# A change to a kernel

A Trainium2 kernel in raw Bass. Each change is traced through the code before it is run; then its result is given, and at the end why.

## The inputs

From the reference program:

~~~python
D_MODEL = 1024
BATCH = 1
SEQ = 256
DEPTH = 1
F32 = jnp.float32
RMS_EPS = 1e-6
N_ATTN_HEADS = 8
ATTN_HEAD_DIM = 64
ATTN_W = N_ATTN_HEADS * ATTN_HEAD_DIM
IDX_HEADS = 16
IDX_DIM = 32
IDX_Q = IDX_HEADS * IDX_DIM
TOPK_MAX = 256
Q_BLOCK = 64
N_BUCKETS = 32
MAX_DISTANCE = 128
RWKV_HEADS = 8
RWKV_HEAD = 64
RWKV_W = RWKV_HEADS * RWKV_HEAD
DECAY_LORA = 64
ICLR_LORA = 64
GATE_LORA = 128
RWKV_IN = 3 * RWKV_W + DECAY_LORA + ICLR_LORA + GATE_LORA
GN_EPS = 64e-5
RWKV_START = 3 * ATTN_W + IDX_Q + IDX_DIM + IDX_HEADS
N_IN = RWKV_START + RWKV_IN + 2 * D_MODEL
IN_SPLITS = (ATTN_W, 2 * ATTN_W, 3 * ATTN_W, 3 * ATTN_W + IDX_Q,
             3 * ATTN_W + IDX_Q + IDX_DIM, RWKV_START,
             RWKV_START + RWKV_IN, RWKV_START + RWKV_IN + D_MODEL)
RWKV_SPLITS = (RWKV_W, 2 * RWKV_W, 3 * RWKV_W, 3 * RWKV_W + DECAY_LORA,
               3 * RWKV_W + DECAY_LORA + ICLR_LORA)
N_EXPERTS = 64
N_GROUPS = 8
TOPK_GROUPS = 4
MOE_TOPK = 8
EXPERT_FF = 256
def setup_inputs(seed=0):
    out = dict(first_inputs(seed))
    for name, value in second_inputs(seed + 1).items():
        if name != "x":
            out[name + "_2"] = value
    return out
def setup_inputs(seed=0):
    import zlib
    import numpy as np
    out = dict(_drawn_inputs(seed))
    spreads = {}
    factors = {'k_k': 5.738,
     'k_a': 5.149,
     'lnx_g': 5.054,
     'lnx_b': 5.701,
     'ev_norm_2': 2.919,
     'diff_lq1_2': 8.0,
     'diff_subln_2': 5.138,
     'mla_g_cq_2': 8.0,
     'mla_g_ckv_2': 8.0,
     'od_norm_2': 6.136,
     'xa_norm_2': 8.0,
     'xa_mem_norm_2': 8.0,
     'final_norm_2': 2.819}
    for name, (base, spread) in spreads.items():
        noise = np.random.default_rng([zlib.crc32(name.encode()), seed]).standard_normal(out[name].shape)
        drawn = base * np.exp(spread * noise) if base else spread * noise
        out[name] = jnp.asarray(drawn.astype(out[name].dtype))
    for name, factor in factors.items():
        out[name] = (out[name] * factor).astype(out[name].dtype)
    return out
~~~

## The kernel

This version passes the check below. Parts that the changes do not touch are left out, as marked.

~~~python
import math
from contextlib import ExitStack
import numpy as np
import concourse.bass as bass
from concourse import mybir
F32 = mybir.dt.float32
FR = mybir.dt.float32r
I32 = mybir.dt.int32
ACT = mybir.ActivationFunctionType
ALU = mybir.AluOpType
AX = mybir.AxisListType
P = 128
S = 256
TT = S // P
D = 1024
DC = D // P
DH = 64
QH = 8
# ... lines 19 to 21 left out
C = 64
NC = S // C
NE = 64
FF = 256
EC = FF // P
CAP = 64
NOVF = (S * 8 - 1) // CAP
NBLK = NE + NOVF
GRP = 8
RING = 8
# ... lines 32 to 37 left out
COLS = (("tshift_mu", 14), ("decay_w0", 4), ("iclr_a0", 4), ("k_k", 4), ("k_a", 4), ("r_k", 4),
        ("lnx_g", 4), ("lnx_b", 4), ("diff_subln_2", 1), ("mla_g_cq_2", 2), ("mla_g_ckv_2", 1))
COL = {}
_at = 0
for _name, _rows in COLS:
    COL[_name] = _at
    _at += _rows
NCOL = _at
# ... lines 46 to 68 left out
    pair = np.stack([(s[:, None] < s[None, :]), (s[:, None] <= s[None, :])], 1)
# ... lines 70 to 81 left out
    bucket = np.where(dist < 16, dist, np.minimum(large, 31))
# ... lines 83 to 92 left out
class Stage:
# ... lines 94 to 105 left out
    def sbuf(self, name, shape, dtype=F32):
        return self.ctx.enter_context(self.nc.sbuf_tensor(f"{self.name}_{name}", shape, dtype))
    def sem(self, name):
        sem = self.ctx.enter_context(self.nc.semaphore(f"{self.name}_{name}"))
        self.sems.append(sem)
        return sem
    def block(self):
        return self.nc.Block()
class Chain:
    def __init__(self, eng, sem):
        self.eng, self.sem, self.n = eng, sem, 0
    def step(self, ins):
        self.n += 1
        ins.then_inc(self.sem, 1)
        self.eng.wait_ge(self.sem, self.n)
        return ins
class Weights:
    def __init__(self, nc, ctx):
        self.slots = ctx.enter_context(nc.sbuf_tensor("weight_ring", [P, RING, SLOT], F32))
        self.landed = [ctx.enter_context(nc.semaphore(f"weights_landed_{i}")) for i in range(RING)]
        self.filled = ctx.enter_context(nc.semaphore("banks_filled"))
        self.n_filled = 0
        self.done_at = {}
        self.items = []
        self.index = {}
        self.issued = 0
        self.chosen = self.chosen_ready = None
        self.chosen_seen = False
    def plan(self, stage, key, source, chunks, cols):
        self.index[key] = len(self.items)
        self.items.append((stage, source, chunks, cols))
    def view(self, key):
        n = self.index[key]
        _, _, chunks, cols = self.items[n]
        return self.slots[:, n % RING, 0:chunks * cols].rearrange("p (c n) -> p c n", c=chunks)
    def arrived(self, pe, key):
        n = self.index[key]
        pe.wait_ge(self.landed[n % RING], 16 * (n // RING + 1))
    def load(self, sp, n):
        _, source, chunks, cols = self.items[n]
        if n >= RING:
            sp.wait_ge(self.filled, self.done_at[n - RING])
        dst = self.slots[:, n % RING, 0:chunks * cols].rearrange("p (c n) -> p c n", c=chunks)
# ... lines 149 to 157 left out
        else:
            sp.dma_start(dst, source).then_inc(self.landed[n % RING], 16)
class Hybrid:
    def __init__(self, nc, dram, out):
        self.nc, self.dram, self.out = nc, dram, out
        self.ctx = ExitStack()
        self.layer, self.scan, self.mixing = ExitStack(), ExitStack(), ExitStack()
        self.psum = self.ctx.enter_context(nc.psum_tensor("psum", [P, 8, 512], F32))
        self.w = Weights(nc, self.ctx)
        self.fetched = [self.ctx.enter_context(nc.semaphore(f"rows_{i}_fetched")) for i in range(8)]
        self.plan_weights()
    def keep(self, name, shape, within=None, side="left"):
        t = (within or self.ctx).enter_context(self.nc.sbuf_tensor(name, shape, F32, side=side))
        return t
    def plan_weights(self):
        d, w = self.dram, self.w
        def wide(stage, name, src, rows_by_chunk, c0, ncols, step=None):
            rows = src.shape[0]
            nk = rows // P
            step = step or SLOT // nk
            how = "(c p) n -> p c n" if rows_by_chunk else "(p c) n -> p c n"
            for i in range(0, ncols, step):
# ... lines 180 to 188 stand in the diff
        wide("z", "w_v", z, False, W_V, 512)
        wide("z", "w_iq", z, False, W_IQ, 512)
        wide("dsa", "w_ga", z, False, W_GA, D)
        wide("dsa", "w_gr", z, False, W_GR, D)
        wide("mix", "w_attn_br", d["w_attn_br"][0], True, 0, D)
        wide("mix", "w_rwkv_br", d["w_rwkv_br"][0], True, 0, D)
        wide("out", "w_out", d["w_out"][0], True, 0, D)
        wide("router", "router_w", d["router_w"][0], False, 0, NE)
# ... lines 197 to 225 left out
    def weight_loads(self, block, name):
# ... lines 227 to 233 left out
        def _(sp):
            w = self.w
            while w.issued < len(w.items) and (w.issued < RING or w.items[w.issued - RING][0] in done):
                w.load(sp, w.issued)
                w.issued += 1
    finished = frozenset()
    def products(self, name, units):
# ... lines 241 to 247 left out
        operand = units[-1].get("operand")
# ... lines 249 to 252 left out
        with Stage(nc, name) as st:
# ... lines 254 to 290 left out
            with nc.Block() as block:
# ... lines 292 to 314 left out
                def drains(eng, who):
                    chain = Chain(eng, steps[who])
                    upto = splits(eng, who)
                    if first_split < len(items):
                        for i, (a, b) in enumerate(parts):
                            if who == "act":
                                nc.scalar.activation(oh[:, a:b], operand[:, a:b], ACT.Copy).then_inc(op_high, 1)
                            else:
                                eng.wait_ge(op_high, i + 1)
# ... lines 324 to 326 left out
                    for i, u in enumerate(units):
                        upto(u["item"] + 1)
                        if u["engine"] == who:
                            eng.wait_ge(filled, base + i + 1)
                            if u["order"] > 1:
                                eng.wait_ge(drained[who], u["order"] - 1)
                            u["drain"](eng, self.psum[:, i % BANKS, :], chain).then_inc(drained[who], 1)
                @block.scalar
                def _(act):
                    drains(act, "act")
# ... lines 337 to 344 stand in the diff
        self.ident = K("identity", [P, P])
        self.blockones = K("head_block_ones", [P, P])
# ... lines 347 to 439 stand in the diff
            g = st.sbuf("gain", [P, D])
            y = st.sbuf("normed", [P, TT, D]) if normed is None else normed
            done = tokens if tokens is not None else y
            stat = st.sbuf("stat", [P, 8])
            landed, stored = st.sem("gain_landed"), st.sem("stored")
            half_sum, summed, rooted, ready, turned = (st.sem(s) for s in ("half_summed", "summed", "rooted", "ready", "turned"))
            drained, steps = {"act": st.sem("drained_by_act"), "dve": st.sem("drained_by_dve")}, st.sem("dve_steps")
            with nc.Block() as block:
                self.weight_loads(block, name)
                def drain(eng, who, copy):
                    for b in range(0 if who == "dve" else 1, 4, 2):
                        eng.wait_ge(turned, b + 1)
                        copy(dst[:, 2 * b:2 * b + 2, :],
                             self.psum[:, b, :].rearrange("p (c s) -> p c s", c=2)).then_inc(drained[who], 1)
                    eng.wait_ge(drained[who], 2)
                @block.scalar
                def _(act):
                    act.dma_start(g[:], gain_dram.partition_broadcast(P)).then_inc(landed, 16)
                    nc.scalar.activation(y[:, 1, :], x[:, 1, :], ACT.Square, accum_out=stat[:, 1:2]).then_inc(half_sum, 1)
                    nc.scalar.activation(stat[:, 7:8], self.ident[:, 0:1], ACT.Sqrt)
                    act.wait_ge(summed, 1)
                    nc.scalar.activation(stat[:, 2:4], stat[:, 0:2], ACT.Sqrt).then_inc(rooted, 1)
# ... lines 462 to 504 left out
        nc, ps = self.nc, self.psum
# ... lines 506 to 524 left out
                def _(act):
                    act.dma_start(g[:], gain_dram.rearrange("(p c) -> p c", p=P)).then_inc(landed, 16)
                    nc.scalar.activation(sq[:, 1, :], x[:, 1, :], ACT.Square, accum_out=stat[:, 1:2]).then_inc(half_sum, 1)
                    nc.scalar.activation(stat[:, 7:8], self.ident[:, 0:1], ACT.Sqrt)
                    act.wait_ge(summed, 1)
                    nc.scalar.activation(stat[:, 2:4], stat[:, 0:2], ACT.Sqrt).then_inc(rooted, 1)
# ... lines 531 to 551 left out
    def to_features(self, key, item_chunks, actT, nk, m0, dst, engine, first=True, last=True, func=None, cols=P):
        nc = self.nc
        def mms(bank, wv, xT):
            return [(bank[0:cols, j * S:(j + 1) * S],
                     [(wv[:, k, m * cols:(m + 1) * cols], xT[:, k, :]) for k in range(nk)])
                    for j, m in enumerate(m0)]
        def drain(eng, bank, chain):
            src = bank[0:cols, 0:len(m0) * S].rearrange("p (c s) -> p c s", c=len(m0))
            if engine == "act":
                return nc.scalar.activation(dst, src, func or ACT.Copy)
            return nc.vector.tensor_copy(dst, src)
        return dict(key=key, operand=actT, mms=mms, engine=engine, drain=drain, first=first, last=last)
    def to_tokens(self, key, actT, nk, c0, ncols, dst, engine, first=True, last=True):
        nc = self.nc
        def mms(bank, wv, xT):
            return [(bank[:, t * 256:t * 256 + ncols],
                     [(xT[:, k, t * P:(t + 1) * P], wv[:, k, c0:c0 + ncols]) for k in range(nk)])
                    for t in range(TT)]
        def drain(eng, bank, chain):
            src = bank.rearrange("p (t n) -> p t n", t=TT)[:, :, 0:ncols]
            if engine == "act":
                return nc.scalar.activation(dst, src, ACT.Copy)
            return nc.vector.tensor_copy(dst, src)
        return dict(key=key, operand=actT, mms=mms, engine=engine, drain=drain, first=first, last=last)
# ... lines 576 to 587 left out
        u.append(dict(key=("w_ikw", 0), mms=mms_ik, engine="dve", drain=drain_ik, last=False))
        u.append(self.to_tokens(("w_ikw", 0), self.hT, DC, ID, IH, self.iw[:, :, :], "dve", first=False))
        for nm, dst in (("w_q", self.qT), ("w_k", self.kT)):
# ... lines 591 to 597 left out
    def rwkv(self):
        nc = self.nc
        with ExitStack() as keep, ExitStack() as projected:
# ... lines 601 to 604 left out
            def T(name, shape):
                return keep.enter_context(nc.sbuf_tensor("rw_" + name, shape, F32))
            SC = [P, 4, S]
            gate, bonus, A, R, V, yT = (T(n, SC) for n in ("gate", "bonus", "A", "R", "V", "yT"))
            BK = T("BK", [P, 2, 4, S])
            B, K = BK[:, 0], BK[:, 1]
# ... lines 611 to 616 stand in the diff
                src = (A, B, K, R)[i]
                return odd[:, (0, 2, 3, 1)[i], h // 2, t0:t1] if h % 2 else src[0:DH, h // 2, t0:t1]
            self.rwkv_chunks(half, B, K, V, BK, odd, pall, gate, bonus, yT)
    def rwkv_prepare(self, z, gate, bonus, A, B, K, R, V, odd, pend, pall):
        nc, col = self.nc, self.column
        SC = [P, 4, S]
        with Stage(nc, "rwprep") as st:
            decay, iclr = st.sbuf("sig_decay", SC), st.sbuf("iclr", SC)
            cum, t1 = st.sbuf("cum", SC), st.sbuf("t1", SC)
# ... lines 626 to 637 stand in the diff
                        dst = z[:, c, 1:S + 1]
                        last = v.scalar_tensor_tensor(out=dst, in0=t1[:, c % 4, :], scalar=col("tshift_mu", c),
# ... lines 640 to 646 left out
                    dve.wait_ge(act_go, 2)
# ... lines 648 to 654 left out
                    dve.wait_ge(act_go, 3)
# ... lines 656 to 660 left out
                        last = v.scalar_tensor_tensor(out=t1[:, c, :], in0=z[:, c, 1:S + 1], scalar=col("r_k", c),
                                                      in1=K[:, c, :], op0=ALU.mult, op1=ALU.mult)
                        last.then_inc(to_pe, 1) if c == 3 else ch.step(last)
                    dve.wait_ge(act_go, 6)
# ... lines 665 to 677 left out
                def _(pe):
                    ps = self.psum
                    def lora(lo, hi, w0, src_chunk, b0, src=None):
                        for m in range(4):
                            rhs = z[lo:hi, src_chunk, 1:S + 1]
                            mm = nc.tensor.matmul(ps[:, b0 + m // 2, (m % 2) * S:(m % 2 + 1) * S],
# ... lines 684 to 689 stand in the diff
                    lora(0, P, 1024, 13, 4)
                    pe.wait_ge(to_pe, 1)
                    for c in range(4):
# ... lines 693 to 703 stand in the diff
                    chs = 0
                    act.wait_ge(dve_go, 1)
# ... lines 706 to 708 left out
                    for m in range(4):
                        i1 = a.activation(decay[:, m, :], self.psum[:, m // 2, (m % 2) * S:(m % 2 + 1) * S],
                                          ACT.Sigmoid, bias=col("decay_w0", m))
                    i1.then_inc(act_go, 1)
# ... lines 713 to 716 left out
                    i1.then_inc(act_go, 1)
                    act.wait_ge(pe_go, 3)
                    for b in range(2):
                        a.activation(gate[:, 2 * b:2 * b + 2, :],
                                     self.psum[:, 4 + b, :].rearrange("p (c s) -> p c s", c=2), ACT.Copy)
                    act.wait_ge(pe_go, 4)
                    for b in range(2):
                        i1 = a.activation(t1[:, 2 * b:2 * b + 2, :],
                                          self.psum[:, 6 + b, :].rearrange("p (c s) -> p c s", c=2), ACT.Sqrt)
                    i1.then_inc(act_go, 1)
                    act.wait_ge(dve_go, 2)
# ... lines 728 to 738 stand in the diff
        with Stage(nc, "rwchunk") as st:
            tok, pairs = st.sbuf("tokens", [P, 3, 2, W]), st.sbuf("pairs", [P, 3, 2, W])
# ... lines 741 to 743 left out
            ps = self.psum
            filled, act_done, steps = st.sem("filled"), st.sem("act_done"), st.sem("dve_steps")
# ... lines 746 to 753 left out
            order, count = [], {"act": 0, "dve": 0}
# ... lines 755 to 777 left out
                def _(act):
                    for j, (kind, i, q) in enumerate(jobs):
                        if kind != "pair":
                            act.wait_ge(filled, j + 1)
                            dst = tok[:, i, q, :] if kind == "tok" else LT[:, q, i * 512:(i + 1) * 512]
                            nc.scalar.activation(dst, ps[:, j % 8, :], ACT.Copy).then_inc(act_done, 1)
# ... lines 784 to 877 left out
            with Stage(nc, "rwseq") as s2:
# ... lines 879 to 883 left out
                with nc.Block() as block:
# ... lines 885 to 948 left out
                    def _(act):
                        for n in range(NC):
# ... lines 951 to 953 left out
                            nc.scalar.activation(Y[:, n % 2, :], ps[0:C, 3 + 4 * (n % 2), :], ACT.Copy).then_inc(act_d, 1)
                            act.wait_ge(act_d, n + 1)
                            yv = Y[:, n % 2, :].rearrange("p (c two s) -> p c two s", two=2, s=C)
                            act.dma_start(yT[0:DH, :, n * C:(n + 1) * C], yv[:, :, 0, :]).then_inc(moved[n % 2], 16)
# ... lines 958 to 965 stand in the diff
                pe2, dve2, act2, st2 = s2.sem("pe2"), s2.sem("dve2"), s2.sem("act2"), s2.sem("steps2")
                @block.tensor
                def _(pe):
                    for c in range(4):
# ... lines 970 to 980 stand in the diff
                    dve.wait_ge(pe2, 1)
                    for b in range(2):
# ... lines 983 to 986 left out
                    v.tensor_tensor(sq[:], yT[:], yT[:], ALU.mult).then_inc(dve2, 1)
# ... lines 988 to 998 left out
                    ch.step(v.tensor_tensor(yT[:], yT[:], bonus[:], ALU.add))
# ... lines 1000 to 1007 stand in the diff
        with Stage(nc, name) as st:
# ... lines 1009 to 1012 left out
            scored, maxed, exped, normed, turned, copied, valued, stored = (st.sem(x) for x in (
                "scored", "maxed", "exped", "normed", "turned", "copied", "valued", "stored"))
            steps = st.sem("dve_steps")
# ... lines 1016 to 1062 left out
                                    ch.step(v.scalar_tensor_tensor(out=dst, in0=src, scalar=scale, in1=units[i]["bias"],
                                                                   op0=ALU.mult, op1=ALU.add))
# ... lines 1065 to 1103 left out
        nc, ps = self.nc, self.psum
        L = lambda n, s: self.keep(n, s, self.mixing)
        self.attnT = L("attn_out", [P, 4, S])
        rows = nc.dram_tensor("bias_rows", [QH, 2 * S], F32).ap()
# ... lines 1108 to 1206 left out
        units = []
# ... lines 1208 to 1213 left out
                        def drain(eng, bank, chain, m=m, gate=gate, key=key):
                            b = bank.rearrange("p (c s) -> p c s", c=2)
                            t = tmp[:].rearrange("p (c s) -> p c s", c=2)
                            if key == "w_attn_br":
                                return nc.vector.tensor_tensor(self.hT[:, m:m + 2, :], b, gate[:, m:m + 2, :], ALU.mult)
                            chain.step(nc.vector.tensor_tensor(t, b, gate[:, m:m + 2, :], ALU.mult))
                            return nc.vector.tensor_tensor(self.hT[:, m:m + 2, :], self.hT[:, m:m + 2, :], t, ALU.add)
# ... lines 1221 to 1225 left out
    def residual(self, name, key, srcT, nk, c0, gate=None):
# ... lines 1227 to 1243 left out
    def moe(self):
        nc, ps, w, d = self.nc, self.psum, self.w, self.dram
        NG, EG = 8, NE // 8
        with Stage(nc, "moe") as st:
# ... lines 1248 to 1310 left out
            with nc.Block() as block:
# ... lines 1312 to 1576 left out
                def _(pool):
# ... lines 1578 to 1580 left out
                    for n in range(16):
# ... lines 1582 to 1584 left out
                        pool.indirect_dma_start(self.fetch_buffer(xg, n), None, rows,
                                                bass.IndirectOffsetOnAxis(ap=row[:, t, k:k + 1], axis=0)).then_inc(fetched[n % 8], 16)
    def fetch_buffer(self, xg, n):
        return xg[:].rearrange("p b c n -> p (b c n)")[:, n % 8 * D:(n % 8 + 1) * D]
    def first_row(self, s):
# ... lines 1590 to 1605 stand in the diff
        self.mixing.close()
        self.moe()
    def mod_row(self, i):
        return self.mod[:, i * D:(i + 1) * D]
    def unit(self, key, groups, dst, src_view, engine, first=True, last=True, scale=None, func=None):
        nc = self.nc
        def drain(eng, bank, chain):
            if engine == "act":
                return nc.scalar.activation(dst, src_view(bank), func or ACT.Copy, scale=scale or 1.0)
            if scale is not None:
                return nc.vector.tensor_scalar(dst, src_view(bank), scale, None, ALU.mult)
            return nc.vector.tensor_copy(dst, src_view(bank))
        return dict(key=key, mms=lambda bank, wv, _: groups(bank, wv), engine=engine, drain=drain, first=first, last=last)
# ... lines 1619 to 1627 left out
    def inverse_root(self, dve, ch, act_sem, wait_at, ms, root, tmp):
        v = self.nc.vector
        dve.wait_ge(act_sem, wait_at)
        ch.step(v.reciprocal(root, root))
        ch.step(v.tensor_tensor(tmp, root, root, ALU.mult))
        ch.step(v.tensor_tensor(tmp, tmp, ms, ALU.mult))
        ch.step(v.tensor_scalar(tmp, tmp, -0.5, 1.5, ALU.mult, ALU.add))
        ch.step(v.tensor_tensor(root, root, tmp, ALU.mult))
    def even_mixer(self):
        nc, ps, d = self.nc, self.psum, self.dram
# ... lines 1638 to 1650 left out
                def _(act):
                    loads = [(chunk[:], d["c_chunk"]), (dist[:], d["c_dist"]), (rope[:], d["c_rope"]),
                             (self.mem[:], d["mem_2"][0].rearrange("(t p) n -> p t n", p=P))]
                    for i, name in enumerate(("diff_lq1_2", "diff_lk1_2", "diff_lq2_2", "diff_lk2_2")):
                        loads.append((lv[:, i, :], d[name][0].partition_broadcast(P)))
                    for dst, src in loads:
                        act.dma_start(dst, src).then_inc(early, 16)
# ... lines 1658 to 1677 left out
                    def _(act):
                        act.wait_ge(summed, 1)
                        nc.scalar.activation(lam[:, 2:4], lam[:, 0:2], ACT.Exp).then_inc(rooted, 1)
                        nc.scalar.activation(stat[:, 1, :], stat[:, 0, :], ACT.Sqrt).then_inc(rooted, 1)
# ... lines 1682 to 1760 left out
                    def _(pe):
                        for t in range(TT):
                            pe.wait_ge(r3, t + 1)
                            for h in range(4):
                                o = (h % 2) * S + t * P
                                mm = nc.tensor.transpose(ps[0:DH, h // 2, o:o + P], out[:, t, h, :], self.ident[:, :])
                        mm.then_inc(t3, 1)
# ... lines 1768 to 1783 left out
                steps, summed, rooted, ready, turned = (st.sem(x) for x in ("steps", "summed", "rooted", "ready", "turned"))
# ... lines 1785 to 1788 left out
                    def _(act):
                        act.wait_ge(summed, 1)
                        nc.scalar.activation(stat[:, 1, :], stat[:, 0, :], ACT.Sqrt).then_inc(rooted, 1)
# ... lines 1792 to 1804 left out
                    def _(pe):
                        pe.wait_ge(ready, 1)
                        for h in range(4):
                            for t in range(TT):
                                o = (h % 2) * S + t * P
                                mm = nc.tensor.transpose(ps[:, h // 2, o:o + P], od[:, t, h * P:(h + 1) * P], self.ident[:, :])
                        mm.then_inc(turned, 1)
# ... lines 1812 to 1823 left out
        nc, ps = self.nc, self.psum
# ... lines 1825 to 1971 left out
    def mlp(self, i):
        nc, ps, w = self.nc, self.psum, self.w
        NG = 16
        with Stage(nc, f"mlps{i}") as st:
# ... lines 1976 to 1980 left out
                def drain(eng, bank, chain, g=g):
                    h = hid[:, 2 * g:2 * g + 2, :]
                    chain.step(nc.scalar.activation(h, bank.rearrange("p (c s) -> p c s", c=2), ACT.Relu))
                    return nc.scalar.activation(h, h, ACT.Square)
# ... lines 1985 to 1994 left out
            with nc.Block() as block:
                self.weight_loads(block, f"mlpd{i}")
                @block.tensor
                def _(pe):
                    for g in range(NG):
                        key, b = (("mlp_w2", i), g), g % 2
                        if g == 0:
                            w.arrived(pe, key)
                            steps = [(hid[:, 0:2, :], w.view(key))]
                        else:
                            pe.wait_ge(low_made, 2 * g)
                            steps = [(hh[:, b], wh[:, b]), (hh[:, b], wl[:, b]), (hl[:, b], wh[:, b])]
                        for t in range(TT):
                            for c in range(2):
                                for s, (a, x) in enumerate(steps):
                                    for half in range(2):
                                        mm = nc.tensor.matmul(ps[:, 2 * t + half, :], a[:, c, t * P:(t + 1) * P],
                                                              x[:, c, half * 512:(half + 1) * 512], start=(g == 0 and c == 0),
                                                              stop=(g == NG - 1 and c == 1 and s == len(steps) - 1),
                                                              skip_group_check=True)
                        mm.then_inc(w.filled, 1)
                @block.scalar
                def _(act):
                    for g in range(1, NG):
                        w.arrived(act, (("mlp_w2", i), g))
                        if g >= 3:
                            act.wait_ge(w.filled, base + g - 1)
                        nc.scalar.activation(wh[:, g % 2], w.view((("mlp_w2", i), g)), ACT.Copy).then_inc(high_made, 1)
                        nc.scalar.activation(hh[:, g % 2], hid[:, 2 * g:2 * g + 2, :], ACT.Copy).then_inc(high_made, 1)
                @block.vector
                def _(dve):
# ... lines 2026 to 2033 left out
                    dve.wait_ge(w.filled, base + NG)
                    for t in range(TT):
                        for half in range(2):
                            x = self.x[:, t, half * 512:(half + 1) * 512]
                            nc.vector.tensor_tensor(x, x, ps[:, 2 * t + half, :], ALU.add).then_inc(added, 1)
# ... lines 2039 to 2045 stand in the diff
        self.mem = self.keep("memory", [P, TT, D])
# ... lines 2047 to 2058 left out
def kernel(**inputs):
# ... lines 2060 to 2062 left out
    arrays, dram = {}, {}
    for name, a in list(inputs.items()) + list(shape_constants().items()):
        a = np.ascontiguousarray(a)
        arrays[f"in_{name}"] = a
        dram[name] = nc.dram_tensor(f"in_{name}", a.shape, mybir.dt.from_np(a.dtype), kind="ExternalInput").ap()
# ... lines 2068 to 2071 left out
~~~

## The check

Each version is built for the chip and then run in the instruction-level simulator with its race detector on. The run must end, and the outputs must be finite and agree with the reference within bounds. A version can fail by a data race, a semaphore race, a deadlock, NaN or inf, wrong values, a read of memory that it has not written, or a refusal by the build. The simulator fills memory that was never written with NaN and refuses most reads of bytes that still belong to an earlier tile.

## Change 1, to the kernel above

~~~diff
--- before.py
+++ after.py
@@ -180,9 +180,13 @@
                 n = min(step, ncols - i)
                 w.plan(stage, (name, i // step), src.rearrange(how, p=P)[:, :, c0 + i:c0 + i + n], nk, n)
         z = d["w_in"][0]
-        wide("mod1", "mod1", d["ada_w"][0], False, 0, 2 * D)
+        ada = d["ada_w"][0].rearrange("(p c) n -> p c n", p=P)
+        for k in range(DC):
+            w.plan("mod1", ("mod1", k), ada[:, k:k + 1, 0:2 * D], 1, 2 * D)
         wide("zr", "w_zr", z, False, W_ZR, 1792)
-        wide("mod2", "mod2", d["ada_w"][0], False, 2 * D, 4 * D)
+        for k in range(2 * DC):
+            c0 = 2 * D * (1 + k // DC)
+            w.plan("mod2", ("mod2", k), ada[:, k % DC:k % DC + 1, c0:c0 + 2 * D], 1, 2 * D)
         wide("z", "w_ikw", z, False, W_IK, 48)
         wide("z", "w_q", z, False, W_Q, 512)
         wide("z", "w_k", z, False, W_K, 512)
@@ -337,8 +341,8 @@
                 @block.vector
                 def _(dve):
                     drains(dve, "dve")
-    def load_constants(self):
-        nc, d = self.nc, self.dram
+    def start(self):
+        nc, d, w, ps = self.nc, self.dram, self.w, self.psum
         K = self.keep
         self.x = K("x_tokens", [P, TT, D])
         self.hT = K("h_features", [P, DC, S])
@@ -347,93 +351,159 @@
         self.causal = K("causal_mask", [P, TT, S])
         self.strict = K("strict_mask", [P, TT, S])
         self.col = K("channel_columns", [P, NCOL])
-        self.wsmall = K("lora_weights", [P, 3 * 512], self.scan, "right")
-        self.c1 = K("c_silu", [P, DC])
         self.relb = K("rel_bias", [32, QH])
         self.bucket = K("bucket_onehot", [32, 2 * S])
         self.count = K("counting", [P, NE + 1])
         self.rbias = K("router_bias", [P, NE])
         self.rwT = K("rwkv_out", [P, 4, S], self.layer)
+        self.wsmall = K("lora_weights", [P, 3 * 512], self.scan, "right")
         self.levels = K("level_masks", [P, 6, P], self.scan, "right")
         self.pair = K("pair_masks", [P, 2, C], self.scan, "right")
         self.restart = K("chunk_restart", [P, S], self.scan, "right")
+        self.c32 = K("c_repeated", [P, DC, 32], self.scan, "right")
+        self.brow = K("modulation_bias", [12, 512], self.scan, "right")
+        self.pick = K("bias_choice", [12, 12, 32], self.scan, "right")
         self.later_landed = self.ctx.enter_context(nc.semaphore("later_constants_landed"))
-        with Stage(nc, "const") as st:
+        with Stage(nc, "start") as st:
             rows = st.sbuf("param_rows", [NCOL, P])
-            landed = st.sem("landed")
-            turned = st.sem("turned")
-            silu = st.sem("silu_done")
-            loads = [
-                (self.c1[:], d["c"][0].rearrange("(p c) -> p c", p=P)),
-                (self.ident[:], d["c_ident"]),
-            ]
+            c1, gain = st.sbuf("c_silu", [P, DC]), st.sbuf("gain", [P, DC])
+            stat, sq = st.sbuf("stat", [P, 8]), st.sbuf("square", [P, TT, D])
+            diag, factor = st.sbuf("diagonal", [P, TT, P]), st.sbuf("factor", [P, S])
+            m4, cols = st.sbuf("modulation_rows", [P, 512]), st.sbuf("modulation_columns", [P, 2, DC])
+            (c_landed, ident_landed, x_landed, gain_landed, bias_landed, strict_landed, rows_landed) = (st.sem(x) for x in (
+                "c_landed", "identity_landed", "x_landed", "gain_landed", "bias_landed", "strict_landed", "rows_landed"))
+            (silu, repeated, x_turned, rows_turned, rows_copied, half_sum, summed, rooted, diag_made, spread, m4_made, cols_turned, cols_made,
+             steps, normed, act_done) = (st.sem(x) for x in (
+                 "silu_done", "c_repeated", "x_turned", "rows_turned", "rows_copied", "half_summed", "summed", "rooted", "diagonal_made",
+                 "factors_spread", "modulation_rows_made", "columns_turned", "columns_made", "dve_steps", "normed", "features_by_act"))
             later = [
-                (self.x[:], d["x"][0].rearrange("(t p) n -> p t n", p=P)), (self.blockones[:], d["c_blockones"]),
-                (self.causal[:], d["c_causal"]), (self.strict[:], d["c_strict"]),
-                (self.levels[:], d["c_levels"]), (self.pair[:], d["c_pair"]), (self.restart[:], d["c_restart"]),
-                (self.relb[:], d["rel_bias"]), (self.bucket[:], d["c_bucket"]),
-                (self.rbias[:], d["router_bias"][0].partition_broadcast(P)), (self.count[:], d["c_count"]),
                 (self.wsmall[0:DH, 0:512], d["decay_up"][0]),
                 (self.wsmall[DH:P, 512:1024], d["iclr_up"][0]),
                 (self.wsmall[:, 1024:1536], d["gate_up"][0]),
+                (self.blockones[:], d["c_blockones"]), (self.restart[:], d["c_restart"]),
+                (self.levels[:], d["c_levels"]), (self.pair[:], d["c_pair"]), (self.causal[:], d["c_causal"]),
+                (self.relb[:], d["rel_bias"]), (self.bucket[:], d["c_bucket"]),
+                (self.rbias[:], d["router_bias"][0].partition_broadcast(P)), (self.count[:], d["c_count"]),
             ]
-            for name, n in COLS:
-                src = d[name]
-                src = src[0] if name != "r_k" else src[0].rearrange("h e -> (h e)")
-                loads.append((rows[COL[name]:COL[name] + n, :], src.rearrange("(r p) -> r p", p=P)))
             self.n_later = len(later)
+            ones = self.strict[:, 0, P:S]
+            base = w.n_filled
+            for k in range(DC):
+                w.done_at[w.index[("mod1", k)]] = base + k + 1
+            w.n_filled = base + DC
             with nc.Block() as block:
-                self.weight_loads(block, "const")
+                self.weight_loads(block, "mod1")
                 @block.scalar
                 def _(act):
-                    for dst, src in loads:
-                        act.dma_start(dst, src).then_inc(landed, 16)
+                    act.dma_start(c1[:], d["c"][0].rearrange("(p c) -> p c", p=P)).then_inc(c_landed, 16)
+                    act.dma_start(self.ident[:], d["c_ident"]).then_inc(ident_landed, 16)
+                    for t in range(TT):
+                        act.dma_start(self.x[:, t, :], d["x"][0, t * P:(t + 1) * P, :]).then_inc(x_landed, 16)
+                    act.dma_start(self.brow[:], d["ada_b"][0].rearrange("(j n) -> j n", n=512)).then_inc(bias_landed, 16)
+                    act.wait_ge(c_landed, 16)
+                    nc.scalar.activation(c1[:], c1[:], ACT.Silu).then_inc(silu, 1)
+                    act.dma_start(self.strict[:], d["c_strict"]).then_inc(strict_landed, 16)
+                    act.dma_start(gain[:], d["norm1_g"][0].rearrange("(p c) -> p c", p=P)).then_inc(gain_landed, 16)
+                    act.wait_ge(x_landed, 16 * TT)
+                    nc.scalar.activation(sq[:, 1, :], self.x[:, 1, :], ACT.Square, accum_out=stat[:, 1:2]).then_inc(half_sum, 1)
+                    act.wait_ge(ident_landed, 16)
+                    nc.scalar.activation(stat[:, 7:8], self.ident[:, 0:1], ACT.Sqrt)
+                    act.wait_ge(summed, 1)
+                    nc.scalar.activation(stat[:, 2:4], stat[:, 0:2], ACT.Sqrt).then_inc(rooted, 1)
+                    for name, n in COLS:
+                        src = d[name]
+                        src = src[0] if name != "r_k" else src[0].rearrange("h e -> (h e)")
+                        act.dma_start(rows[COL[name]:COL[name] + n, :], src.rearrange("(r p) -> r p", p=P)).then_inc(rows_landed, 16)
                     for dst, src in later:
                         act.dma_start(dst, src).then_inc(self.later_landed, 16)
-                    act.wait_ge(landed, 16 * len(loads))
-                    nc.scalar.activation(self.c1[:], self.c1[:], ACT.Silu).then_inc(silu, 1)
-                    act.wait_ge(silu, 1)
+                    act.wait_ge(cols_made, 1)
+                    act.wait_ge(normed, 4)
+                    for c in range(4, DC):
+                        nc.scalar.activation(self.hT[:, c, :], self.hT[:, c, :], ACT.Identity, bias=cols[:, 0, c:c + 1],
+                                             scale=cols[:, 1, c:c + 1]).then_inc(act_done, 1)
+                    act.wait_ge(act_done, 4)
                 @block.tensor
                 def _(pe):
-                    pe.wait_ge(landed, 16 * len(loads))
-                    nc.tensor.transpose(self.psum[:, 0, 0:NCOL], rows[:, :], self.ident[0:NCOL, 0:NCOL]).then_inc(turned, 1)
+                    pe.wait_ge(ident_landed, 16)
+                    pe.wait_ge(x_landed, 16 * TT)
+                    for c in range(DC):
+                        for t in range(TT):
+                            o = (c % 2) * S + t * P
+                            mm = nc.tensor.transpose(ps[:, c // 2, o:o + P], self.x[:, t, bass.DynSlice(c, P, DC)], self.ident[:, :])
+                    mm.then_inc(x_turned, 1)
+                    pe.wait_ge(repeated, 2)
+                    pe.wait_ge(bias_landed, 16)
+                    for k in range(DC):
+                        self.matvec(pe, ("mod1", k), 4, k)
+                        if k == 4:
+                            pe.wait_ge(diag_made, TT)
+                            pe.wait_ge(strict_landed, 16)
+                            nc.tensor.matmul(ps[:, 5, 0:S], ones, diag[:].rearrange("p t q -> p (t q)"), start=True,
+                                             stop=True).then_inc(spread, 1)
+                    pe.wait_ge(m4_made, 1)
+                    for v in range(2):
+                        for half in range(2):
+                            j = 2 * v + half
+                            for c in range(DC):
+                                mm = nc.tensor.matmul(ps[half * DH:(half + 1) * DH, 6, v * DC + c:v * DC + c + 1],
+                                                      m4[:, bass.DynSlice(c, DH, DC)], self.ident[:, 32 * j:32 * j + 1],
+                                                      start=True, stop=True)
+                    mm.then_inc(cols_turned, 1)
+                    pe.wait_ge(rows_landed, 16 * len(COLS))
+                    nc.tensor.transpose(ps[:, 7, 0:NCOL], rows[:, :], self.ident[0:NCOL, 0:NCOL]).then_inc(rows_turned, 1)
                 @block.vector
                 def _(dve):
-                    dve.wait_ge(turned, 1)
-                    nc.vector.tensor_copy(self.col[:], self.psum[:, 0, 0:NCOL]).then_inc(turned, 1)
-                    dve.wait_ge(turned, 2)
-    def await_constants(self):
-        with self.nc.Block() as block:
-            @block.scalar
-            def _(act):
-                act.wait_ge(self.later_landed, 16 * self.n_later)
+                    v, ch = nc.vector, Chain(dve, steps)
+                    dve.wait_ge(ident_landed, 16)
+                    v.tensor_copy(self.pick[:], self.ident[0:12, 0:12].unsqueeze(2).to_broadcast([12, 12, 32])).then_inc(repeated, 1)
+                    dve.wait_ge(silu, 1)
+                    v.tensor_copy(self.c32[:], c1[:].unsqueeze(2).to_broadcast([P, DC, 32])).then_inc(repeated, 1)
+                    dve.wait_ge(x_landed, 16 * TT)
+                    ch.step(v.tensor_tensor_reduce(out=sq[:, 0, :], in0=self.x[:, 0, :], in1=self.x[:, 0, :], scale=1.0, scalar=0.0,
+                                                   op0=ALU.mult, op1=ALU.add, accum_out=stat[:, 0:1]))
+                    dve.wait_ge(half_sum, 1)
+                    v.tensor_scalar(stat[:, 0:2], stat[:, 0:2], 1.0 / D, 1e-6, ALU.mult, ALU.add).then_inc(summed, 1)
+                    dve.wait_ge(summed, 1)
+                    self.inverse_root(dve, ch, rooted, 1, stat[:, 0:2], stat[:, 2:4], stat[:, 4:6])
+                    for t in range(TT):
+                        v.tensor_scalar(diag[:, t, :], self.ident[:], stat[:, 2 + t:3 + t], None, ALU.mult).then_inc(diag_made, 1)
+                    dve.wait_ge(spread, 1)
+                    ch.step(v.tensor_copy(factor[:], ps[:, 5, 0:S]))
+                    dve.wait_ge(x_turned, 1)
+                    for b in range(4):
+                        v.tensor_tensor(self.hT[:, 2 * b:2 * b + 2, :], ps[:, b, :].rearrange("p (c s) -> p c s", c=2),
+                                        factor[:].unsqueeze(1).to_broadcast([P, 2, S]), ALU.mult).then_inc(normed, 1)
+                    dve.wait_ge(normed, 4)
+                    dve.wait_ge(w.filled, base + DC)
+                    v.tensor_copy(m4[:], ps[:, 4, :]).then_inc(m4_made, 1)
+                    dve.wait_ge(gain_landed, 16)
+                    dve.wait_ge(cols_turned, 1)
+                    ch.step(v.tensor_copy(cols[:].rearrange("p v c -> p (v c)"), ps[:, 6, 0:2 * DC]))
+                    v.scalar_tensor_tensor(out=cols[:, 1, :], in0=cols[:, 1, :], scalar=1.0, in1=gain[:], op0=ALU.add,
+                                           op1=ALU.mult).then_inc(cols_made, 1)
+                    dve.wait_ge(cols_made, 1)
+                    for c in range(4):
+                        ch.step(v.tensor_scalar(self.hT[:, c, :], self.hT[:, c, :], cols[:, 1, c:c + 1], cols[:, 0, c:c + 1],
+                                                ALU.mult, ALU.add))
+                    dve.wait_ge(rows_turned, 1)
+                    v.tensor_copy(self.col[:], ps[:, 7, 0:NCOL]).then_inc(rows_copied, 1)
+                    dve.wait_ge(rows_copied, 1)
+    def matvec(self, pe, key, bank, k):
+        nc, w = self.nc, self.w
+        w.arrived(pe, key)
+        wv = w.view(key)
+        for j in range(4):
+            mm = nc.tensor.matmul(self.psum[32 * j:32 * j + 32, bank, :], self.c32[:, k, :], wv[:, 0, j * 512:(j + 1) * 512],
+                                  start=(k == 0), stop=False, skip_group_check=True)
+        if k == DC - 1:
+            part = 0 if key[0] == "mod1" else 1 + key[1] // DC
+            for j in range(4):
+                mm = nc.tensor.matmul(self.psum[32 * j:32 * j + 32, bank, :], self.pick[:, 4 * part + j, :], self.brow[:, :],
+                                      start=False, stop=True, skip_group_check=True)
+        mm.then_inc(w.filled, 1)
     def column(self, name, i=0, p0=0, p1=P):
         at = COL[name] + i
         return self.col[p0:p1, at:at + 1]
-    def modulation(self, name, mod, c0, ncols):
-        nc = self.nc
-        with Stage(nc, name + "c") as st:
-            cb = st.sbuf("c_repeated", [P, DC, P])
-            made, landed = st.sem("made"), st.sem("bias_landed")
-            with nc.Block() as block:
-                @block.scalar
-                def _(act):
-                    act.dma_start(mod[:], self.dram["ada_b"][0, c0:c0 + ncols].partition_broadcast(P)).then_inc(landed, 16)
-                @block.vector
-                def _(dve):
-                    nc.vector.tensor_copy(cb[:], self.c1[:].unsqueeze(2).to_broadcast([P, DC, P])).then_inc(made, 1)
-                    dve.wait_ge(made, 1)
-            units = []
-            for i in range(ncols // 256):
-                def mms(bank, wv, c):
-                    return [(bank[:, 0:256], [(c[:, k, :], wv[:, k, :]) for k in range(DC)])]
-                def drain(eng, bank, chain, i=i):
-                    m = mod[:, i * 256:(i + 1) * 256]
-                    if i == 0:
-                        eng.wait_ge(landed, 16)
-                    return nc.vector.tensor_tensor(m, bank[:, 0:256], m, ALU.add)
-                units.append(dict(key=(name, i), operand=cb, mms=mms, engine="dve", drain=drain))
-            self.products(name, units)
     def norm(self, name, x, dst, gain_dram, modulate=None, out_dram=None, tokens=None, normed=None):
         nc = self.nc
         with Stage(nc, name) as st:
@@ -611,6 +681,7 @@
             odd = T("odd_heads", [DH, 4, 4, S])
             pend = T("chunk_decay", [P, 4, NC])
             pall = T("chunk_decay_heads", [DH, 4, 2, NC])
+            self.mod_rows = T("modulation_rows", [P, 2, 512])
             self.rwkv_prepare(z, gate, bonus, A, B, K, R, V, odd, pend, pall)
             projected.close()
             def half(i, h, t0, t1):
@@ -626,12 +697,18 @@
             pp, pprev, pinv = st.sbuf("p", SC), st.sbuf("pprev", SC), st.sbuf("pinv", SC)
             steps, act_go, dve_go, pe_go = st.sem("dve_steps"), st.sem("act_to_dve"), st.sem("dve_to_act"), st.sem("pe_done")
             to_pe, act_steps, moved = st.sem("to_pe"), st.sem("act_steps"), st.sem("odd_moved")
+            w, base = self.w, self.w.n_filled
+            for k in range(2 * DC):
+                w.done_at[w.index[("mod2", k)]] = base + k + 1
+            w.n_filled = base + 2 * DC
+            rows_copied = st.sem("modulation_rows_copied")
             with nc.Block() as block:
-                self.weight_loads(block, "rwprep")
+                self.weight_loads(block, "mod2")
                 @block.vector
                 def _(dve):
                     ch = Chain(dve, steps)
                     v = nc.vector
+                    dve.wait_ge(self.later_landed, 16 * self.n_later)
                     ch.step(v.memset(z[:, :, 0:1], 0.0))
                     for c in (12, 13, 0, 1, 2, 3, 4, 5, 6, 7, 8, 9, 10, 11):
                         ch.step(v.tensor_tensor(t1[:, c % 4, :], z[:, c, 0:S], z[:, c, 1:S + 1], ALU.subtract))
@@ -684,6 +761,7 @@
                                                   self.wsmall[lo:hi, w0 + m * P:w0 + (m + 1) * P], rhs,
                                                   start=True, stop=True)
                         mm.then_inc(pe_go, 1)
+                    pe.wait_ge(self.later_landed, 16 * self.n_later)
                     pe.wait_ge(act_steps, 2)
                     lora(0, DH, 0, 12, 0)
                     lora(DH, P, 512, 12, 2)
@@ -693,11 +771,17 @@
                         mm = nc.tensor.matmul(ps[:, 6 + c // 2, (c % 2) * S:(c % 2 + 1) * S], self.blockones[:, :],
                                               t1[:, c, :], start=True, stop=True)
                     mm.then_inc(pe_go, 1)
+                    pe.wait_ge(act_go, 1)
+                    for k in range(DC):
+                        self.matvec(pe, ("mod2", k), 0, k)
                     pe.wait_ge(to_pe, 2)
+                    pe.wait_ge(act_go, 3)
                     for c in range(4):
                         mm = nc.tensor.matmul(ps[:, 6 + c // 2, (c % 2) * S:(c % 2 + 1) * S], self.blockones[:, :],
                                               t1[:, c, :], start=True, stop=True)
                     mm.then_inc(pe_go, 1)
+                    for k in range(DC):
+                        self.matvec(pe, ("mod2", DC + k), 1, k)
                 @block.scalar
                 def _(act):
                     a = nc.scalar
@@ -728,11 +812,16 @@
                     a.activation(pprev[:], decay[:], ACT.Exp, scale=-DECAY).then_inc(act_go, 1)
                     a.activation(pinv[:], cum[:], ACT.Exp, scale=DECAY).then_inc(act_go, 1)
                     a.activation(pp[:], cum[:], ACT.Exp, scale=-DECAY).then_inc(act_go, 1)
+                    act.wait_ge(w.filled, base + DC)
+                    a.activation(self.mod_rows[:, 0, :], self.psum[:, 0, :], ACT.Copy).then_inc(rows_copied, 1)
                     act.wait_ge(dve_go, 3)
                     for i, src in enumerate((A, R, B, K)):
                         act.dma_start(odd[:, i, :, :], src[DH:P, :, :]).then_inc(moved, 16)
                     act.dma_start(pall[:, :, 1, :], pend[DH:P, :, :]).then_inc(moved, 16)
+                    act.wait_ge(w.filled, base + 2 * DC)
+                    a.activation(self.mod_rows[:, 1, :], self.psum[:, 1, :], ACT.Copy).then_inc(rows_copied, 1)
                     act.wait_ge(moved, 80)
+                    act.wait_ge(rows_copied, 2)
     def rwkv_chunks(self, half, B, K, V, BK, odd, pall, gate, bonus, yT):
         nc = self.nc
         W = QH * DH
@@ -958,8 +1047,12 @@
                             act.dma_start(yT[DH:P, :, n * C:(n + 1) * C], yv[:, :, 1, :]).then_inc(moved[n % 2], 16)
                         act.wait_ge(moved[0], 16 * NC)
                         act.wait_ge(moved[1], 16 * NC)
+        self.scan.close()
+        self.mod = self.keep("modulation_2", [P, 4 * D], self.layer, "right")
         with Stage(nc, "rwgn") as s2:
             mean, sq = s2.sbuf("mean", [P, 4, S]), s2.sbuf("sq", [P, 4, S])
+            choose = s2.sbuf("row_choice", [P, 4, P])
+            chosen, widened, kept = s2.sem("choice_made"), s2.sem("rows_widened"), s2.sem("rows_kept")
             ps = self.psum
             with nc.Block() as block:
                 self.weight_loads(block, "rwnorm")
@@ -970,11 +1063,21 @@
                         mm = nc.tensor.matmul(ps[:, c // 2, (c % 2) * S:(c % 2 + 1) * S], self.blockones[:, :], yT[:, c, :],
                                               start=True, stop=True)
                     mm.then_inc(pe2, 1)
+                    def widen(i):
+                        if i >= 4:
+                            pe.wait_ge(kept, i - 3)
+                        nc.tensor.matmul(ps[:, 4 + i % 4, :], choose[:, i % 4, :], self.mod_rows[:, i // 4, :], start=True,
+                                         stop=True).then_inc(widened, 1)
+                    pe.wait_ge(chosen, 1)
+                    for i in range(4):
+                        widen(i)
                     pe.wait_ge(dve2, 1)
                     for c in range(4):
                         mm = nc.tensor.matmul(ps[:, 2 + c // 2, (c % 2) * S:(c % 2 + 1) * S], self.blockones[:, :], sq[:, c, :],
                                               start=True, stop=True)
                     mm.then_inc(pe2, 1)
+                    for i in range(4, 8):
+                        widen(i)
                 @block.vector
                 def _(dve):
                     v, ch = nc.vector, Chain(dve, st2)
@@ -1000,8 +1103,18 @@
                     ch.step(v.tensor_tensor(self.rwT[:], yT[:], gate[:], ALU.mult))
                 @block.scalar
                 def _(act):
+                    nc.scalar.activation(choose[:], self.ident[:, 0:P:32].unsqueeze(2).to_broadcast([P, 4, P]),
+                                         ACT.Copy).then_inc(chosen, 1)
+                    def keep_row(i):
+                        act.wait_ge(widened, i + 1)
+                        nc.scalar.activation(self.mod[:, i * 512:(i + 1) * 512], ps[:, 4 + i % 4, :], ACT.Copy).then_inc(kept, 1)
+                    for i in range(4):
+                        keep_row(i)
                     act.wait_ge(dve2, 2)
                     nc.scalar.activation(mean[:], mean[:], ACT.Sqrt).then_inc(act2, 1)
+                    for i in range(4, 8):
+                        keep_row(i)
+                    act.wait_ge(kept, 8)
     def attend(self, name, units, scale, ns=1, neg_lam=None):
         nc, ps = self.nc, self.psum
         n = len(units)
@@ -1590,16 +1703,7 @@
         kind, i = BLOCKS[s]
         return CAP * i if kind == "base" else CAP * (NE + i)
     def hybrid_layer(self):
-        d = self.dram
-        with ExitStack() as m1:
-            mod1 = m1.enter_context(self.nc.sbuf_tensor("modulation_1", [P, 2 * D], F32))
-            self.modulation("mod1", mod1, 0, 2 * D)
-            self.await_constants()
-            self.norm("norm1", self.x, self.hT, d["norm1_g"][0], modulate=(mod1[:, 0:D], mod1[:, D:2 * D]))
         self.rwkv()
-        self.scan.close()
-        self.mod = self.keep("modulation_2", [P, 4 * D], self.layer)
-        self.modulation("mod2", self.mod, 2 * D, 4 * D)
         self.project_z()
         self.sparse_attention()
         self.mix_and_project()
@@ -2039,7 +2143,7 @@
                     dve.wait_ge(added, 4)
     def run(self):
         nc, d = self.nc, self.dram
-        self.load_constants()
+        self.start()
         self.hybrid_layer()
         self.layer.close()
         self.norm("final_g", self.x, None, d["final_g"], tokens=self.x)
~~~

### Trace

1. The hunks in order.
   - Plan: mod1 becomes 8 items of [P,1,2048], and mod2 becomes 16.
   - `start` replaces `load_constants`, `await_constants`, the mod1 products and norm1. It uses banks 0-3 for x transposes, 4 for the matvec, 5 for factors, 6 for columns and 7 for parameter rows. New scan tensors are `c32`, `brow`, `pick`.
   - `matvec` is new and `modulation` is gone.
   - `rwkv` gains `mod_rows` (4 KiB).
   - rwprep runs 16 matvecs in banks 0 and 1, with new waits on `later_landed` and `act_go`.
   - Before rwgn, scan closes and `self.mod` is allocated on the right. rwgn gains `choose`, and `widen` on banks 4-7.
   - `hybrid_layer` shrinks accordingly, and `run` calls `start`.

2. Ring. The old mod1 used 256 columns times 8 chunks, so a slot holds 2048 floats and one new item fills it. Items: mod1 0-7, w_zr 8-14 (1792/256 = 7), mod2 15-30, w_ikw 31. Item 15 needs item 7, `done_at` 8. Item 23 (mod2 8) needs item 15, which is mod2 0. Its `done_at` is set before the "mod2" block, so SP waits for base+1 and PE raises it at the first matvec. Item 30 needs item 22, base+8. Item 31 needs item 23, base+9. Each `landed` value is reached only after the preceding fill was consumed. The body that forms `done` is left out; the stage names passed match the planned names.

3. `matvec` arithmetic. For k=0, j=0..3, the matmul writes partitions 32j..32j+31 with start=True. The Trainium skill's PSUM page has start clear the bits of the written quadrants only, so the four starts do not clear one another. k=1..7 accumulate. At k=7 `pick[:, 4*part+j, :]` is [12,32] with ones in row 4part+j, and `brow` is [12,512]. Parts are 0 for mod1, 1+7//8=1 and 1+15//8=2 for mod2, so rows 0-3, 4-7, 8-11. Starts 0/32/64/96 are legal column tiles. K=12 starts at row 0, overlapping the full row group, so it is no disjoint row tile.

4. Index order. `ada` is "(p c)", `c1` is "(p c)", and the transposes take features c+8p. Column matmul: `m4[:, DynSlice(c, 64, 8)]` against `ident[:, 32j]` gives feature 512·half+8i+c on partition 64·half+i, which is 8p+c. j=2v+half puts shift in v=0 and scale in v=1. `(scale+1)*gain` then matches the old modulate order (first D as shift), as far as the printed call shows.

5. Is `self.strict[:, 0, P:S]` all ones? If strict means token < column, row p<128 against columns 128..255 is all ones; the reverse orientation would be zero. The defining line is left out. The printed `pair` masks use row < column, which agrees with the name `ones`. The point stays open, leaning to ones.

6. `start` ordering on DVE and ACT. Half sums go to stat columns 0 and 1 on separate engines. DVE waits `half_sum` 1, increments `summed`, and waits for it itself. ACT roots into 2:4. `inverse_root` chains every step. `diag` follows the last chain step. ACT's dummy Sqrt writes column 7 after `ident_landed`. c1: silu in place, and DVE reads it after `silu` 1. `pick` and `c32` make `repeated` 2, which PE awaits.

7. `start` ordering on PE. At k=4 PE waits for diag 2 and strict 16; neither needs PE work, so there is no cycle. DVE reads bank 5 while PE writes bank 4, then banks 0-3 after `x_turned`. Bank 4 is read at filled = base+8, the last matvec's increment. Bank 6 is written only after `m4_made`, and read after `cols_turned`. Bank 7 follows with the parameter rows. hT chunks 0-3 are modulated by DVE and 4-7 by ACT, both after `normed` 4 and `cols_made`. No two engines share a bank unordered.

8. DMA counts. `x_landed` is awaited at 32 (two DMAs), `rows_landed` at 16 times 11, `later_landed` at 16 times 12: only full totals, so no early fill passes a wait. Moved waits: DVE and PE await `later_landed` before `restart`, `wsmall` and `blockones`. ACT's printed rwprep operands include `col`, which was written inside `start`. `causal`, `relb`, `count` and `rbias` come in later blocks.

9. rwprep banks. Decay uses 0-1, iclr 2-3, gate 4-5, squares 6-7. `act_go` 1 is raised by the last read of 0-1, and ACT is FIFO, so matvec into bank 0 is free. The `act_go` 3 wait covers the Sqrt reads of 6-7 before they are rewritten. Can it hang? `act_go` 3 needs `pe_go` 4, which is three loras plus the first square group, all issued before. ACT waits base+8 after raising `act_go` 6; PE's first eight matvecs need only `act_go` 1 and the weights. Base+16 needs `to_pe` 2 from DVE, whose printed waits go up to `act_go` 6. It terminates. ACT reads bank 0 while PE may write bank 1, which is disjoint.

10. rwgn. `choose[p,j,m]=ident[p,32j]`, so widen i yields row 32(i%4) of half i//4, and `mod` columns i·512 cover 4D. widen(4) waits `kept` 1, bank 4 drained; widen(7) waits 4. ACT keeps 0-3, then waits `dve2` 2. That needs PE's second group, issued before widen(4). There is no cycle. ACT holds on `kept` 8.

11. Lifetime and space. Scan closes after the rwseq block, and its printed readers lie earlier. `c32`, `brow` and `pick` end with rwprep. `mod` on the right may cover scan bytes and 1 KiB more, after block ends. Peak in rwprep from printed sizes:
   - ring 65536, persistent tensors 28380, scan 15360;
   - keep 53440, z about 14392, stage 28672.

   That makes 205780, against about 208 KiB usable, so about 7,000 bytes are spare.

12. Weighing. No printed line shows a race, a cycle or an index slip. The open points are the orientation of `strict` (wrong values) and space in the left-out rwchunk and rwseq allocations (build refusal). The riskiest new access is matvec into bank 0 during rwprep, closed by `pe.wait_ge(act_go, 1)`. For the reuse of banks 6-7 it is `pe.wait_ge(act_go, 3)`. The forecast is that the version passes.

Verdict before the run: it passes the check (chance of passing: 78 in 100).

### Result

The version passed the check. It also gave the right result on a Trainium2 chip.

## Why change 1 passed

A near version failed with a semaphore race:

~~~text
SemaphoreRace: Pool (I-298) clears semaphore 122:start_bias_landed from 16 to 0 but is not ordered after these increments of it, which may then land after it:
  Activation (I-82) (incremented it to 16)
~~~

From that version to this one:

~~~diff
--- before.py
+++ after.py
@@ -433,4 +433,5 @@
                     mm.then_inc(x_turned, 1)
                     pe.wait_ge(repeated, 2)
+                    pe.wait_ge(bias_landed, 16)
                     for k in range(DC):
                         self.matvec(pe, ("mod1", k), 4, k)
~~~

The easiest place to break is the bias DMA. ACT issues `act.dma_start(self.brow[:], ...).then_inc(bias_landed, 16)`, and the bytes are first read deep inside `matvec`, at `k == DC - 1`, through `self.brow[:, :]`. The helper waits only for its weights, and the only wait on the load's own semaphore is `pe.wait_ge(bias_landed, 16)` before the loop.

That wait does two jobs. It orders the DMA write before the PE read of `brow`. It is also the only printed wait on that semaphore, so it places the increment before everything that follows PE's end of the block.

The near version lacks only this line. Its message shows Pool's I-298 clearing `start_bias_landed` from 16 to 0, unordered after Activation's I-82, which is likely the `brow` load. The rule comes from the message: a clear must be ordered after every earlier increment of its semaphore, which may otherwise land after it. The message does not report the read of `brow` in the near version.

The reuse of PSUM banks holds through `pe.wait_ge(act_go, 1)` for bank 0 and `pe.wait_ge(act_go, 3)` for banks 6 and 7.

The trace in hindsight. The forecast was right. Steps 7, 9 and 10 carry it, with their counts confirmed. The gap is `bias_landed`: step 3 checks the shape of `brow` but not who writes it, and steps 7 and 8 pass over its wait, which the near version shows to be necessary. Recounted: 12 later loads, 11 column loads, ring items 0 to 31, 205780 bytes in rwprep with about 7,000 spare. Step 5 rested on a left-out mask line and step 11 on left-out allocations. The result settles both: `ones` serves as ones, and the space fits. Step 2 leaned on the left-out lines that form `done`; the test against it is printed.

To carry over. When a change splits one load semaphore into one per DMA, list for each the wait that precedes both the first read, including reads inside helper functions, and the clear at the end of the stage.
